# A change to a kernel

A Trainium2 kernel in raw Bass. Each change is traced through the code before it is run; then its result is given, and at the end why.

## The inputs

From the reference program:

~~~python
D_MODEL = 1024
BATCH = 1
SEQ = 256
DEPTH = 2
DEC_BATCH = 8
DEC_SEQ = 8
PAST_LEN = 2048
PAGE_SIZE = 128
HEAD_DIM = 64
N_HEADS = 8
N_KV_HEADS = 2
GROUP = N_HEADS // N_KV_HEADS
ATTN_DIM = N_HEADS * HEAD_DIM
KV_DIM = N_KV_HEADS * HEAD_DIM
WINDOW = 128
ATTN_SCALE = HEAD_DIM ** -0.5
CONV_DIM = 256
CONV_WIDTH = 3
N_MEM = 256
MEM_HEADS = 4
MEM_DIM = MEM_HEADS * HEAD_DIM
N_BRANCH = 3
IN_DIM = ATTN_DIM + 2 * KV_DIM + 3 * CONV_DIM + MEM_DIM + N_BRANCH * D_MODEL
D_FF = 2816
N_EXPERTS = 8
TOP_K = 2
N_DENSE = (DEPTH + 1) // 2
N_MOE = DEPTH // 2
ALPHA = (2 * DEPTH) ** 0.25
BETA = (8 * DEPTH) ** -0.25
LN_EPS = 1e-5
kernel_name = "hybrid_swa_sink_shortconv_memxattn_moe_deepnorm_step"
~~~

The reference program's inputs, by name, type and shape:

~~~text
x_prompt: float32 [1, 256, 1024]
x_sample: float32 [8, 8, 1024]
mem_prompt: float32 [1, 256, 1024]
cache_win_k: float32 [2, 8, 128, 2, 64]
cache_win_v: float32 [2, 8, 128, 2, 64]
cache_conv: float32 [2, 8, 2, 256]
cache_mem_k: float32 [2, 8, 256, 4, 64]
cache_mem_v: float32 [2, 8, 256, 4, 64]
w_in: float32 [2, 1024, 4864]
conv_w: float32 [2, 3, 256]
sink: float32 [2, 8]
p_attn: float32 [2, 512, 1024]
p_conv: float32 [2, 256, 1024]
p_mem: float32 [2, 256, 1024]
w_o: float32 [2, 1024, 1024]
w_mem_k: float32 [2, 1024, 256]
w_mem_v: float32 [2, 1024, 256]
ln1_g: float32 [2, 1024]
ln1_b: float32 [2, 1024]
ln2_g: float32 [2, 1024]
ln2_b: float32 [2, 1024]
ffn_w_gate: float32 [1, 1024, 2816]
ffn_w_up: float32 [1, 1024, 2816]
ffn_w_down: float32 [1, 2816, 1024]
router_w: float32 [1, 1024, 8]
router_b: float32 [1, 8]
exp_w_gate: float32 [1, 8, 1024, 2816]
exp_w_up: float32 [1, 8, 1024, 2816]
exp_w_down: float32 [1, 8, 2816, 1024]
~~~

## The kernel

This version passes the check below. Parts that the changes do not touch are left out, as marked.

~~~python
from contextlib import ExitStack
import concourse.bass as bass
from concourse import mybir
F32 = mybir.dt.float32
F32R = mybir.dt.float32r
BF16 = mybir.dt.bfloat16
I32 = mybir.dt.int32
U32 = mybir.dt.uint32
ALU = mybir.AluOpType
ACT = mybir.ActivationFunctionType
AX = mybir.AxisListType.X
P = 128
D = 1024
KD = D // P
# ... lines 15 to 18 left out
T = NP + NS
HD = 64
NEG = -1.0e30
SCALE = HD ** -0.5
ALPHA = 4 ** 0.25
EPS = 1e-5
FF = 2816
NBLK = FF // 256
# ... lines 27 to 34 left out
HI_RING = 3
HALVES = (slice(0, UNIT // 2), slice(UNIT // 2, UNIT))
RING_MOE = 11
AHEAD = HI_RING - 1
# ... lines 39 to 52 left out
STREAM = layer_units(0)[:2] + MEM_UNITS + layer_units(0)[2:] + ffn_units() + layer_units(1)
N_DENSE = len(STREAM)
UNIT_OF = {u: n for n, u in enumerate(STREAM)}
# ... lines 56 to 59 left out
        at, width = HIDDEN[h]
# ... lines 61 to 73 left out
MOE_FIRST = RING_MOE - 3
# ... lines 75 to 114 left out
    after = {0: [], 1: [("event", "memk", 0, 0)], 3: []}
# ... lines 116 to 128 left out
        after[w].sort(key=lambda x: 3 if x[0] == "event" and x[1] != "probs" else order[x[0]])
# ... lines 130 to 164 left out
def build_trunk(nc, A, O):
    with ExitStack() as ctx:
# ... lines 167 to 169 left out
        def at(name, shape, dt, offset):
            words = 1
            for s in shape[1:]:
                words *= s
            assert offset + 4 * words <= end, (name, offset + 4 * words - end)
            return nc.alloc_sbuf_tensor_at(name, shape, dt, offset=offset)
# ... lines 176 to 182 left out
        def sem(name):
            return ctx.enter_context(nc.semaphore(name))
# ... lines 185 to 193 left out
        mean_of = take("mean_of", [P, P])
        mask_win = take("mask_win", [P, 256])
        mask_dec = take("mask_dec", [P, 2, 192])
        vecs = take("vecs", [P, 76])
# ... lines 198 to 200 left out
        small = take("small", [P, 64])
# ... lines 202 to 213 left out
        xh = take("xh", [P, KD, T], F32R)
        xl = take("xl", [P, KD, T], F32R)
        mkT = take("mkT", [P, 2, 2, 256])
        mv = take("mv", [P, 2, 2, 256])
        mix_at = place["at"]
# ... lines 219 to 245 left out
        ustage = at("ustage", [16, 256], F32, mix_at + 4 * 14 * T)
        wstage = at("wstage", [P, NB, P], F32, place["at"] - 4 * 3 * 2048)
        xstage = at("xstage", [P, 3, D], F32, mix_at)
        mstage = at("mstage", [P, 2, D], F32, mix_at + 12288)
        mTh = at("mTh", [P, KD, NP], F32R, oah_at)
        mTl = at("mTl", [P, KD, NP], F32R, oah_at + 8192)
        mtok = at("mtok", [P, 2, 2, 256], F32, mix_at + 36864)
        vstage = at("vstage", [76, P], F32, mix_at + 40960)
        hTh = at("hTh", [P, 22, T], F32R, mix_at)
        hTl = at("hTl", [P, 22, T], F32R, mix_at + 4 * 22 * T)
        silu = at("silu", [P, 2, 2, T], F32, mix_at + 8 * 22 * T)
        hfull = at("hfull", [P, 2, 2, T], F32, mix_at + 8 * 22 * T + 16 * T)
        stats_at = (mix_at + 4 * KD * T, mix_at + 8 * 22 * T)
        stats = [at(f"stats{i}", [P, 6, T], F32, stats_at[i]) for i in range(2)]
        S1, S2, SQ, SHIFT, MU = 0, 1, 2, 4, 5
        POOL_TILES = (1, 2, 3, 4)
# ... lines 262 to 267 stand in the diff
        xtokh = take("xtokh", [P, 2, D], F32R)
        xtokl = take("xtokl", [P, 2, D], F32R)
        xsam = take("xsam", [P, D], F32R)
        xel = take("xel", [P, KD, 2 * P], F32R)
        acc = take("acc", [P, 3, D])
# ... lines 273 to 276 left out
        ygh = take("ygh", [P, 2, D], F32R)
        ygl = take("ygl", [P, 2, D], F32R)
# ... lines 279 to 291 left out
        stat = take("stat", [P, 3, 4])
        total_i = take("total_i", [P, 1], I32)
        moe_end = place["at"]
        place["at"] = small_at
        chosenb = take("chosenb", [P, 3, NE], BF16)
# ... lines 297 to 302 stand in the diff
        rank_of = at("rank_of", [P, P], BF16, uout_at + 256)
        rank_sam = at("rank_sam", [64, P], BF16, uout_at + 512)
        rw = at("rw", [P, KD, NE], F32, uout_at + 768)
        place["at"] = moe_end
        yraw = [nc.alloc_sbuf_tensor_at(f"yraw{j}", [P, D], F32, offset=ygh_at + 4 * D * j) for j in range(2)]
        place_tmp, place_row, share = top[:, :, 0:2], top[:, :, 2:4], top[:, :, 4:6]
        place_idx, token_idx, rank_e, limit = topi[:, :, 0:2], topi[:, :, 2:4], chosen, cnt[:, 0:1]
        row_at = [rows_at + 4 * D * i for i in range(5)] + [rows_at]
        rows = [nc.alloc_sbuf_tensor_at(f"rows{i}", [P, D], F32, offset=o) for i, o in enumerate(row_at)]
        slots_in = [nc.alloc_sbuf_tensor_at(f"slots_in{j}", [P, D], F32, offset=rows_at + 4 * D * j) for j in range(2)]
        ybuf = nc.dram_tensor("ybuf", (ROUNDS * NE * P, D), F32).ap()
# ... lines 314 to 316 left out
        yout = at("yout", [P, 3, D], F32, scratch_at)
        junk = at("junk", [P, 3, D], F32, scratch_at + 4 * 3 * D)
# ... lines 319 to 324 left out
        gain = at("gain", [P, D], F32, ring_at + 4 * UNIT)
        shift = at("shift", [P, D], F32, ring_at + 4 * UNIT + 4 * D)
        low_moe = low + [at(f"low{s}", [P, UNIT], F32R, ext_at + 4 * UNIT * (s - RING))
                         for s in range(RING, RING_MOE)]
        ps = ctx.enter_context(nc.psum_tensor("ps", [P, 8, 512], F32))
# ... lines 330 to 336 stand in the diff
        DOWN_BANK = (4, 5, 6, 7, 0, 1, 2, 3)
        ld = [sem(f"loaded{s}") for s in range(RING_MOE)]
        hi_done = sem("hi_done")
        lo_done = sem("lo_done")
        unit_done = sem("unit_done")
# ... lines 342 to 382 left out
        resid = sem("resid")
        first_mm = sem("first_mm")
        first_cp = sem("first_cp")
        shifted = sem("shifted")
# ... lines 387 to 391 left out
        mean_mm = sem("mean_mm")
        mean_cp = sem("mean_cp")
        var_done = sem("var_done")
        centered = sem("centered")
        squared = sem("squared")
        fold_mm = sem("fold_mm")
        var_mm = sem("var_mm")
        rstd_mm = sem("rstd_mm")
# ... lines 400 to 405 stand in the diff
        xl_done = sem("xl_done")
        ff_silu = sem("ff_silu")
        ff_h = sem("ff_h")
        ff_hi = sem("ff_hi")
# ... lines 410 to 464 left out
        START = [(bank, k % 3, 4 * (k // 3)) for k, bank in enumerate((2, 3, 4, 5, 6, 7))]
# ... lines 466 to 469 left out
        def wait_out(eng, l, tile):
            unit, last, mids = OUT_SIGNAL[tile]
            if last:
                eng.wait_ge(unit_done, UNIT_OF[layer_units(l)[unit]] + 1)
# ... lines 474 to 480 left out
        def attention_out(j):
# ... lines 482 to 489 left out
            parts = []
# ... lines 491 to 528 left out
        def _(sp):
# ... lines 530 to 535 left out
            for n, u in enumerate(STREAM):
# ... lines 537 to 542 left out
                if n >= RING:
                    sp.wait_ge(unit_done, n - RING + 1)
# ... lines 545 to 554 left out
            def expert_unit(e, m):
                unit = EXPERT[m % NX]
                s = (m + MOE_FIRST) % RING_MOE
                if unit[0] == "d":
                    i = unit[1]
                    src = A["exp_w_down"][0][expert(e), 256 * i:256 * i + 256, :]
                    sp.dma_start(tiled(raw_moe[s], D), src.rearrange("o (k p) n -> p (o k) n", p=P)).then_inc(ld[s], 16)
# ... lines 562 to 565 left out
            def pair_of_experts(step, before=0, first=False, final=False):
# ... lines 567 to 571 left out
                for m in range(2, NPAIR if final else NPAIR + 2):
# ... lines 573 to 587 left out
                    sp.wait_ge(unit_done, step * NPAIR + (N_DENSE - RING_MOE + m + 1))
# ... lines 589 to 613 left out
        def _(pool):
            steps = [0]
            def link(ins):
                steps[0] += 1
                ins.then_inc(pchain, 1)
                pool.wait_ge(pchain, steps[0])
# ... lines 620 to 662 left out
            def sums(L):
                st = stats[L % 2]
# ... lines 665 to 680 left out
            for l in range(2):
# ... lines 682 to 723 left out
                if l == 0:
                    pool.wait_ge(pv_mm, NJ)
                    pool.wait_ge(ff_silu, 1)
# ... lines 727 to 730 left out
            pool.wait_ge(unit_done, N_DENSE)
# ... lines 732 to 765 left out
        def _(act):
            def hi(n):
                if n >= N_DENSE:
                    hi_moe(0, n - N_DENSE)
                    return
                act.wait_ge(ld[n % RING], LD_VALUE[n])
                if n >= HI_RING:
                    act.wait_ge(unit_done, n - HI_RING + 1)
                act.activation(high[n % HI_RING][:, columns(n)], raw[n % RING][:, columns(n)], ACT.Copy).then_inc(hi_done, 1)
            def hi_moe(step, m):
                s = (m + MOE_FIRST) % RING_MOE
                act.wait_ge(ld[s], step * LDX_STEP + (LD_BASE[s] + 16 * (m // RING_MOE + 1)))
                act.wait_ge(unit_done, step * NPAIR + (N_DENSE + m - HI_RING + 1))
                act.activation(high[(N_DENSE + m) % HI_RING][:, :], raw_moe[s][:, :], ACT.Copy).then_inc(hi_done, 1)
            def start_part(k):
                act.wait_ge(start_tr, k + 1)
                bank, t, f = START[k]
                t0, tn = TILES[t]
                src = ps[:, bank, :].rearrange("p (f t) -> p f t", t=P)[:, :, 0:tn]
                act.activation((xh if k < X_STARTS else mTh)[:, f:f + 4, t0:t0 + tn], src, ACT.Copy).then_inc(start_hi, 1)
            for h, done in ((0, first_hi), (1, hi_done)):
# ... lines 787 to 789 left out
                act.activation(high[0][:, HALVES[h]], raw[0][:, HALVES[h]], ACT.Copy).then_inc(done, 1)
            hi(1)
            act.wait_ge(const, CONSTS)
            def memory():
                for n, u in enumerate(MEM_UNITS):
                    hi(UNIT_OF[u] + AHEAD)
                    if n in (1, 2):
                        l = n - 1
                        act.wait_ge(mkT_tr, l + 1)
                        act.activation(mkT[:, l, :, :], ps[:, 4 + l, :].rearrange("p (a m) -> p a m", m=256),
                                       ACT.Copy).then_inc(mkT_cp, 1)
            def event_copy(l, e):
                kind, g, r = e
                act.wait_ge(tr_mm, l * N_EVENTS + EVENT_NO[e] + 1)
                if kind == "memk":
                    act.activation(mem_kT[:, 2 * r:2 * r + 2, :, :],
                                   ps_tr[:, :, :].rearrange("p b (a m) -> p b a m", m=256), ACT.Copy).then_inc(tr_cp, 1)
                elif kind == "kvtok":
# ... lines 808 to 811 left out
                    act.activation(uext[:, :, NP + 2:].rearrange("p f (b t) -> p f b t", t=TS + 2)[:, :, :, 0:2],
                                   ps_tr[:, 0, 384:416].rearrange("p (f b r) -> p f b r", f=2, r=2),
                                   ACT.Copy).then_inc(tr_cp, 1)
                elif kind == "conv":
                    act.activation(uout[:, :], ps_tr[0:18, 0, 0:256], ACT.Copy).then_inc(tr_cp, 1)
                elif kind == "wink":
                    act.activation(win_kT[:, :, :], ps_tr[:, :, :].rearrange("p b (s m) -> p (b s) m", m=P),
                                   ACT.Copy).then_inc(tr_cp, 1)
                else:
# ... lines 821 to 823 left out
                    if jk == "smem":
                        act.activation(pT[:, :, 0:128], ps_tr[:, :, 0:128], ACT.Copy).then_inc(tr_cp, 1)
                    elif jk == "pmem" or (jk == "pwin" and ji[0] == 1):
                        act.activation(pT[:, :, :], ps_tr[:, :, :], ACT.Copy).then_inc(tr_cp, 1)
                    elif jk == "pwin":
                        act.activation(pT[:, 0, :], ps_tr[:, 0, :], ACT.Copy).then_inc(tr_cp, 1)
                    else:
                        act.activation(pT[:, 0, :], ps_tr[:, 0, :], ACT.Copy)
                        act.activation(pT[0:64, 1, :], ps_tr[0:64, 1, :], ACT.Copy).then_inc(tr_cp, 1)
            def exps(l, j):
# ... lines 834 to 842 left out
                for g in range(n):
                    src, scale = (sc, 1.0) if win else (ps_sc, SCALE)
                    last = act.activation(sc[:, g, 0:w], src[:, g, 0:w], ACT.Exp, bias=small[:, 8 + g:9 + g],
                                          scale=scale, accum_out=small[:, 16 + g:17 + g])
# ... lines 847 to 849 left out
            def by_token(l, j):
                act.wait_ge(pvt_mm, 2 * l + JOBS[j][1] + 1)
                act.activation(otok[:, :], ps[:, 3, 0:256], ACT.Copy).then_inc(pvt_cp, 1)
# ... lines 853 to 857 left out
            def z_copy(l, f):
# ... lines 859 to 871 left out
                elif f < 2:
                    p = f
                    act.wait_ge(zeroed, 2 * l + 2)
                    act.activation(qmT[:, p, :], src[:, 0:NP], ACT.Copy)
                    for a in range(2):
                        h = slice(64 * a, 64 * a + 64)
                        last = act.activation(qm_diag[h, p, :, (2 * p + a) * 8:(2 * p + a) * 8 + 8],
                                              src[h, NP:T].rearrange("p (b t) -> p b t", t=8), ACT.Copy)
                else:
# ... lines 881 to 884 left out
                    last = act.activation(gate[:, g, :], src, ACT.Tanh, scale=0.5)
                last.then_inc(z_cp, 1)
            def first_mean(L):
                act.wait_ge(first_mm, L + 1)
                act.activation(stats[L % 2][:, SHIFT, :], ps[:, FIRST, 0:T], ACT.Copy, scale=4.0).then_inc(first_cp, 1)
            def square(L, f):
                if f < 2:
                    act.wait_ge(shifted, 2 * L + f + 1)
                else:
# ... lines 894 to 910 stand in the diff
                for f in range(KD):
                    act.wait_ge(normed, KD * L + f + 1)
                    g, b = vecs[:, vec + f:vec + f + 1], vecs[:, vec + 16 + f:vec + 17 + f]
                    out, done = (x, x_done) if not split else (xh, xh_done) if f < 2 else (x, x_full)
                    act.activation(out[:, f, :], sq[:, f, :], ACT.Identity, scale=g, bias=b).then_inc(done, 1)
                    if split and f >= 3:
                        rounded(f - 1)
                if split:
                    rounded(KD - 1)
            def mixer(l):
                units = layer_units(l)
                for i, u in enumerate(units):
                    n = UNIT_OF[u]
                    hi(n + AHEAD)
                    if u[0] == "z":
# ... lines 926 to 929 left out
                        if i == BETWEEN_TILES:
                            continue
                        if u[2] == 9:
                            act.wait_ge(conv_done, l + 1)
                            act.activation(och[:, :, :], hbc[:, 4:6, :], ACT.Copy).then_inc(och_done, 1)
                    if l == 0 and i == 0:
                        for k in range(X_STARTS, len(START)):
                            start_part(k)
                        continue
# ... lines 939 to 949 left out
                    if u[0] == "pattn":
                        for f in range(4 * u[2], 4 * u[2] + 4):
                            act.wait_ge(merge_done, l * len(MERGES) + MERGE_NO[("pattn", f)] + 1)
                            act.activation(xh[:, f, :], merged[:, f, :], ACT.Copy, scale=0.5).then_inc(mh_done, 1)
                    if u[0] == "wo" and u[2] >= 1:
                        if u[2] == 1:
# ... lines 956 to 966 stand in the diff
                    if half == 1:
                        act.wait_ge(unit_done, UNIT_OF[("fg", 0, i)] + 1)
                        if i >= 2:
                            act.wait_ge(ff_h, i - 1)
                        act.activation(silu[:, i % 2, :, :], ps[:, 4 * (i % 2):4 * (i % 2) + 2, 0:T], ACT.Silu).then_inc(ff_silu, 1)
            act.wait_ge(ff_h, NBLK)
            act.activation(hTh[:, 2 * NBLK - 2:2 * NBLK, :], hfull[:, (NBLK - 1) % 2, :, :], ACT.Copy).then_inc(ff_hi, 1)
            for i in range(NDOWN):
                hi(UNIT_OF[("fd", 0, i)] + AHEAD)
# ... lines 976 to 981 left out
            layer_norm(1, True, 32)
            mixer(1)
            layer_norm(2, False, 8)
            def xtok_hi(k):
                t, half = k % 3, slice(512 * (k // 3), 512 * (k // 3) + 512)
                act.wait_ge(xt_mm, k + 1)
                if t < 2:
                    act.activation(xtokh[:, t, half], ps[:, XT_BANK[k], :], ACT.Copy).then_inc(xt_hi, 1)
                else:
                    act.activation(xsam[:, half], ps[:, XT_BANK[k], :], ACT.Copy).then_inc(xt_hi, 1)
            def gathered(first, c, bank=7, scale=1.0 / ALPHA):
                act.wait_ge(gath_mm, first + (c + 1))
                act.activation(xeh[:, 2 * c:2 * c + 2, :], ps[:, bank, :].rearrange("p (f s) -> p f s", s=2 * P),
                               ACT.Copy, scale=scale).then_inc(xe_hi, 1)
            def hidden_hi(at, h):
                tiles = HIDDEN[h][1] // P
                act.wait_ge(e_tr, at + (h + 1))
                act.activation(heh[:, HID_TILE[h]:HID_TILE[h] + tiles, :],
                               ps[:, 6, 0:P * tiles].rearrange("p (f s) -> p f s", s=P), ACT.Copy).then_inc(e_hi, 1)
            act.wait_ge(rt_mm, 1)
            act.wait_ge(ld_const, CONST_LOADS + 32)
            act.activation(logitT[:, :], ps[0:NE, 0, 0:T], ACT.Identity, bias=rb[:, 0:1]).then_inc(rt_bias, 1)
# ... lines 1004 to 1007 left out
            def residual(k):
                half = slice(512 * (k // 3), 512 * (k // 3) + 512)
                act.wait_ge(xt_lo, k + 1)
                act.activation(acc[:, k % 3, half], ps[:, XT_BANK[k], :], ACT.Copy, scale=ALPHA).then_inc(acc_cp, 1)
# ... lines 1012 to 1020 left out
            act.activation(row_f[:, 2:3], eps[:, 0:1], ACT.Copy).then_inc(e_silu, 1)
            def pair_of_experts(step, before=0, first=False, final=False):
                act.activation(row_f[:, 3:4], eps[:, 0:1], ACT.Silu)
                for m in range(NPAIR):
# ... lines 1025 to 1027 left out
                    if n in SILU_AT:
                        h = SILU_AT[n]
                        act.activation(sil[:, h % 2, 0:HIDDEN[h][1]], ps[:, 2 + h % 2, 0:HIDDEN[h][1]],
                                       ACT.Silu).then_inc(e_silu, 1)
# ... lines 1032 to 1035 left out
                    if n == NX - 1 and not final:
                        act.wait_ge(unit_done, step * NPAIR + (N_DENSE + m + 1))
                        if not first:
                            act.wait_ge(y_stored, before * 32 + 16 * (j + 1))
                        act.activation(yraw[j][:, :], ps[:, 0:2, :].rearrange("p b n -> p (b n)"), ACT.Copy).then_inc(y_out, 1)
                    if n == NX - 1 and final:
                        act.wait_ge(unit_done, step * NPAIR + (N_DENSE + m + 1))
                        act.wait_ge(y_stored, before * 32 + 16 * (j + 1))
                        act.wait_ge(slot_cp, 3)
                        for h in LAST_PARTS[j]:
                            act.activation(ygh[:, j, h], ps[:, 0:2, :].rearrange("p b n -> p (b n)")[:, h], ACT.Copy,
                                           scale=gs[:, j:j + 1]).then_inc(y_hi, 1)
# ... lines 1048 to 1055 left out
            def total_of(t):
                act.wait_ge(acc_done, t + 4)
                act.activation(yout[:, t, :], acc[:, t, :], ACT.Copy, accum_out=stat[:, t, 0:1]).then_inc(sum_done, 1)
            def deviation(t):
# ... lines 1060 to 1063 left out
                act.activation(stat[:, t, 3:4], stat[:, t, 2:3], ACT.Sqrt, scale=1.0 / D, bias=eps[:, 0:1]).then_inc(sdev_done, 1)
# ... lines 1065 to 1071 left out
        def _(dve):
            links = [0]
            def link(ins):
                links[0] += 1
                ins.then_inc(chain, 1)
                dve.wait_ge(chain, links[0])
            def lo_moe(step, m):
                s = (m + MOE_FIRST) % RING_MOE
                dve.wait_ge(hi_done, step * NPAIR + (N_DENSE + m + 1))
                dve.tensor_tensor(low_moe[s][:, :], raw_moe[s][:, :],
                                  high[(N_DENSE + m) % HI_RING][:, :].bitcast(F32), ALU.subtract).then_inc(lo_done, 1)
            def lo(n):
                if n >= N_DENSE:
                    lo_moe(0, n - N_DENSE)
                    return
                dve.wait_ge(hi_done, n + 1)
                cols = columns(n)
                dve.tensor_tensor(low[n % RING][:, cols], raw[n % RING][:, cols],
                                  high[n % HI_RING][:, cols].bitcast(F32), ALU.subtract).then_inc(lo_done, 1)
            def start_part(k):
                bank, t, f = START[k]
# ... lines 1093 to 1096 left out
                dve.tensor_tensor(low_part[:, f:f + 4, t0:t0 + tn], src,
                                  high_part[:, f:f + 4, t0:t0 + tn].bitcast(F32), ALU.subtract).then_inc(start_lo, 1)
            for h, (before_it, done) in enumerate(((first_hi, first_lo), (hi_done, lo_done))):
# ... lines 1100 to 1102 left out
                dve.tensor_tensor(low[0][:, HALVES[h]], raw[0][:, HALVES[h]],
                                  high[0][:, HALVES[h]].bitcast(F32), ALU.subtract).then_inc(done, 1)
            lo(1)
            def masks():
# ... lines 1107 to 1111 left out
                for bg in range(2):
                    first, last_key = row_f[:, 2:3], row_f[:, 3:4]
# ... lines 1114 to 1119 left out
            def memory():
                for n, u in enumerate(MEM_UNITS):
# ... lines 1122 to 1124 left out
                    dve.wait_ge(unit_done, UNIT_OF[u] + 1)
# ... lines 1126 to 1128 left out
                dve.tensor_copy(vecs[:, :], ps[:, 7, 0:76]).then_inc(vconst, 1)
                dve.wait_ge(start_lo, X_STARTS)
                link(dve.tensor_tensor(x[:, :, :], xh[:, :, :].bitcast(F32), xl[:, :, :].bitcast(F32), ALU.add))
            def scores(l, j):
# ... lines 1133 to 1135 left out
                if kind in ("smem", "pmem"):
# ... lines 1137 to 1139 left out
                    dve.tensor_scalar(small[:, 8:8 + n], small[:, 0:n], -SCALE, None, ALU.mult).then_inc(sc_cp, 1)
# ... lines 1141 to 1161 left out
                dve.tensor_tensor(v(12), v(8), nsink, ALU.subtract).then_inc(sc_cp, 1)
            def normalise(l, j):
# ... lines 1164 to 1170 left out
                dve.tensor_tensor(sc[:, 0:n, 0:w], sc[:, 0:n, 0:w],
                                  small[:, 20:20 + n].unsqueeze(2).to_broadcast([P, n, w]), ALU.mult).then_inc(probs, 1)
# ... lines 1173 to 1200 left out
            def merge(l, kind, f):
                out = ps[:, out_bank(l, OUT_NO[(kind, f)]), 0:T]
                wait_out(dve, l, (kind, f))
                if kind == "pconv":
                    dve.scalar_tensor_tensor(merged[:, f, :], gate[:, f, :], 1.0, out,
                                             ALU.add, ALU.mult).then_inc(merge_done, 1)
                else:
                    link(dve.scalar_tensor_tensor(gate[:, f, :], gate[:, f, :], 1.0, out, ALU.add, ALU.mult))
                    dve.tensor_tensor(merged[:, f, :], merged[:, f, :], gate[:, f, :], ALU.add).then_inc(merge_done, 1)
            def merged_lo(l, f):
                dve.wait_ge(mh_done, KD * l + f + 1)
                dve.scalar_tensor_tensor(xl[:, f, :], merged[:, f, :], 0.5, xh[:, f, :].bitcast(F32),
                                         ALU.mult, ALU.subtract).then_inc(ml_done, 1)
            def shift_first(L):
                dve.wait_ge(first_cp, L + 1)
                for f in range(2):
                    dve.tensor_tensor(x[:, f, :], x[:, f, :], stats[L % 2][:, SHIFT, :], ALU.subtract).then_inc(shifted, 1)
            def centre_late(L, f):
                if f == KD - 1:
                    dve.wait_ge(squared, KD * L + KD)
                dve.tensor_tensor(x[:, f, :], x[:, f, :], stats[L % 2][:, MU, :], ALU.subtract).then_inc(centered_late, 1)
            def shift_ahead(L, f):
                dve.scalar_tensor_tensor(x[:, f, :], x[:, f, :], ALPHA, stats[L % 2][:, SHIFT, :], ALU.mult, ALU.subtract
                                         ).then_inc(ahead, 1)
            def add_out(L, f, out):
                if f < 2:
                    dve.scalar_tensor_tensor(x[:, f, :], x[:, f, :], ALPHA, out, ALU.mult, ALU.add).then_inc(resid, 1)
                else:
                    dve.wait_ge(ahead, 6 * L + f - 1)
                    dve.tensor_tensor(x[:, f, :], x[:, f, :], out, ALU.add).then_inc(resid, 1)
# ... lines 1231 to 1236 stand in the diff
                link(dve.tensor_tensor(fold_sq, fold_mean, fold_mean, ALU.mult))
                dve.wait_ge(var_mm, L + 1)
                dve.tensor_tensor(fold_dev, ps[:, FOLD_SQ, 0:FOLD], fold_sq, ALU.subtract).then_inc(var_done, 1)
                dve.wait_ge(std_done, L + 1)
# ... lines 1241 to 1253 stand in the diff
                    if f < 2:
                        dve.wait_ge(x_new, 2 * L + f + 1)
                    dve.wait_ge(xh_done, KD * L + f + 1)
                    dve.tensor_tensor(xl[:, f, :], x[:, f, :], xh[:, f, :].bitcast(F32), ALU.subtract).then_inc(xl_done, 1)
                for f in range(KD):
                    normal(f)
                    if 2 <= f < 2 + len(OWN_TILES) - 1:
                        centre_late(L, OWN_TILES[f - 1])
                    if vec is None:
# ... lines 1263 to 1270 stand in the diff
                                                 vecs[:, vec + 16 + f:vec + 17 + f].to_broadcast([P, T]), ALU.mult, ALU.add
                                                 ).then_inc(x_new, 1)
                    if f == 0:
                        low_part(0)
                if vec is not None:
                    low_part(KD - 2)
                    low_part(KD - 1)
            def mixer(l):
                pending = None
                for i, u in enumerate(layer_units(l)):
                    if u[0] == "pattn":
                        for f in range(4 * u[2], 4 * u[2] + 4):
                            merge(l, "pattn", f)
                            if f == 1:
                                lo(UNIT_OF[u] + AHEAD)
# ... lines 1286 to 1288 left out
                        if u[2] == 1:
                            lo(UNIT_OF[u] + AHEAD)
# ... lines 1291 to 1315 left out
                    if u == ("z", l, 9):
                        dve.wait_ge(och_done, l + 1)
                        dve.tensor_tensor(ocl[:, :, :], hbc[:, 4:6, :], och[:, :, :].bitcast(F32), ALU.subtract).then_inc(ocl_done, 1)
                        dve.wait_ge(ocl_done, l + 1)
                    if u[0] == "wo":
                        if u[2] == 1:
                            shift_first(2 * l)
                            shift_ahead(2 * l, 2)
                            shift_ahead(2 * l, 3)
                        residual(l, 2 * u[2])
                        if u[2] == 1:
                            shift_ahead(2 * l, 4)
# ... lines 1328 to 1343 stand in the diff
                lo(UNIT_OF[("fu", 0, i)] + AHEAD)
                dve.wait_ge(ff_silu, i + 1)
                dve.wait_ge(unit_done, UNIT_OF[("fu", 0, i)] + 1)
                if i >= 2:
                    dve.wait_ge(ff_lo, i - 1)
                dve.tensor_tensor(hfull[:, i % 2, :, :], silu[:, i % 2, :, :],
                                  ps[:, 4 * (i % 2) + 2:4 * (i % 2) + 4, 0:T], ALU.mult).then_inc(ff_h, 1)
            ffn_low(NBLK - 1)
            for i in range(NDOWN):
                lo(UNIT_OF[("fd", 0, i)] + AHEAD)
# ... lines 1354 to 1359 left out
                if part == 2:
                    dve.wait_ge(down_mm, p + 1)
                    add_out(1, 2 * p, ps[:, DOWN_BANK[2 * p], 0:T])
                    dve.wait_ge(unit_done, UNIT_OF[("fd", 0, i)] + 1)
# ... lines 1364 to 1370 left out
            def xtok_lo(k):
                t, half = k % 3, slice(512 * (k // 3), 512 * (k // 3) + 512)
                dve.wait_ge(xt_hi, k + 1)
                if t < 2:
                    dve.tensor_tensor(xtokl[:, t, half], ps[:, XT_BANK[k], :], xtokh[:, t, half].bitcast(F32),
                                      ALU.subtract).then_inc(xt_lo, 1)
                else:
                    dve.tensor_tensor(xsam[64:128, half], ps[64:128, XT_BANK[k], :], xsam[64:128, half].bitcast(F32),
                                      ALU.subtract).then_inc(xt_lo, 1)
# ... lines 1380 to 1385 left out
            dve.tensor_tensor(pair[:, :, 0:1], top[:, :, 1:2], top[:, :, 0:1], ALU.subtract).then_inc(rt_diff, 1)
# ... lines 1387 to 1409 left out
            def gate_columns(step):
# ... lines 1411 to 1414 left out
                dve.tensor_tensor(gsplit[:, :, :, 1], gcur[:, :, :], gsplit[:, :, :, 0].bitcast(F32),
                                  ALU.subtract).then_inc(gc_done, 1)
            def tokens_lo(first, c, bank=7, scale=1.0 / ALPHA):
                dve.wait_ge(xe_hi, first + (c + 1))
                dve.scalar_tensor_tensor(xel[:, 2 * c:2 * c + 2, :], ps[:, bank, :].rearrange("p (f s) -> p f s", s=2 * P), scale,
                                         xeh[:, 2 * c:2 * c + 2, :].bitcast(F32), ALU.mult, ALU.subtract).then_inc(xe_lo, 1)
# ... lines 1421 to 1472 left out
            def hidden_lo(at, h):
# ... lines 1474 to 1476 left out
                dve.tensor_tensor(hel[:, to, :], ps[:, 6, 0:P * tiles].rearrange("p (f s) -> p f s", s=P),
                                  heh[:, to, :].bitcast(F32), ALU.subtract).then_inc(e_lo, 1)
            dve.wait_ge(acc_cp, 6)
            def pair_of_experts(step, before=0, first=False, final=False, next_final=False):
                for m in range(NPAIR):
                    j, n = divmod(m, NX)
                    at = step * 12 + 6 * j
                    for h in MULT_AT.get(n, ()):
                        width = HIDDEN[h][1]
                        dve.wait_ge(e_silu, at + (h + 2))
                        dve.wait_ge(unit_done, step * NPAIR + (N_DENSE + NX * j + LAST_UNIT["u", h] + 1))
# ... lines 1488 to 1529 left out
            def last_add(g):
                half = slice(512 * (g % 2), 512 * (g % 2) + 512)
# ... lines 1532 to 1559 left out
        def _(pe):
            def product(out, wh, wl, ah, al, first, last):
                pe.matmul(out, wh, ah, start=first, stop=False)
                pe.matmul(out, wl, ah, start=False, stop=False)
                return pe.matmul(out, wh, al, start=False, stop=last)
# ... lines 1565 to 1567 left out
            def start_part(k):
                bank, t, f0 = START[k]
# ... lines 1570 to 1579 left out
            def memory():
                pe.wait_ge(start_lo, len(START))
                for n, u in enumerate(MEM_UNITS):
                    wh, wl = weights(UNIT_OF[u])
# ... lines 1584 to 1593 left out
                    last.then_inc(unit_done, 1)
# ... lines 1595 to 1733 left out
            def free_bank(l, q):
# ... lines 1735 to 1738 left out
                    return
                kind, f = OUTS[q - 5 if q in MEM_LAST else q - 3]
                if kind == "z":
                    pe.wait_ge(z_cp, l * 38 + f + 1)
                elif kind == "wo":
# ... lines 1744 to 1755 stand in the diff
                    done = pe.matmul(ps[32 * g:32 * g + 32, bank, 0:FOLD], mean_of[:, 0:32], tile[:, FOLD * g:FOLD * g + FOLD],
                                     start=first, stop=last)
                return done
            def first_sums(L):
                st = stats[L % 2]
                pe.wait_ge(summed, 5 * L + 5)
                mean_tile(MEAN[L], st[:, S1, :], True, False)
# ... lines 1763 to 1769 stand in the diff
                fold_tile(FOLD_MEAN, x[:, KD - 2, :], False, False)
                pe.wait_ge(squared, KD * L + KD - 1)
                fold_tile(FOLD_SQ, st[:, SQ + KD % 2, :], False, False)
                pe.wait_ge(resid, KD * L + KD)
                fold_tile(FOLD_MEAN, x[:, KD - 1, :], False, True).then_inc(fold_mm, 1)
# ... lines 1775 to 1782 stand in the diff
                    last = pe.matmul(rstd[:, g, :], mean_of[r, :], fold_rstd[r, :],
                                     start=True, stop=True)
                last.then_inc(rstd_mm, 1)
            def first_two_units(n):
                parts = [weights(n), weights(n + 1)]
                for k in range(KD):
                    pe.wait_ge(xl_done, KD + k + 1)
                    for q in range(4):
                        wh, wl = parts[q // 2]
                        c = slice(256 * k + 128 * (q % 2), 256 * k + 128 * (q % 2) + 128)
                        if k == 0 and q < 3:
                            free_bank(1, q)
                        last = product(ps[:, out_bank(1, q), 0:T], wh[:, c], wl[:, c], xh[:, k, :], xl[:, k, :],
                                       k == 0, k == KD - 1)
                        if k == KD - 1:
                            last.then_inc(unit_done if q % 2 else out_mm, 1)
            def mixer(l):
                for i, u in enumerate(layer_units(l)):
                    n = UNIT_OF[u]
                    if n == 0:
                        pe.wait_ge(first_lo, 1)
                        wh, wl = high[0], low[0]
                    else:
                        wh, wl = weights(n)
# ... lines 1807 to 1857 left out
                    if l == 0 or i > 1:
                        last.then_inc(unit_done, 1)
                    if l == 0 and i == 0:
# ... lines 1861 to 1863 left out
                        continue
                    if l == 0 and i == 1:
                        memory()
                    for work in SLOTS.get(i, ()) if i != BETWEEN_TILES else ():
                        if work[0] == "pv":
                            values(l, work[1])
                        elif work[0] == "turn":
                            turn_values(l, work[1])
                        elif work[0] == "event":
                            event(l, work[1:])
# ... lines 1874 to 1891 stand in the diff
                    n = UNIT_OF[(kind, 0, i)]
                    wh, wl = weights(n)
                    if i >= 2 and half == 0:
# ... lines 1895 to 1900 stand in the diff
                    last.then_inc(unit_done, 1)
            for i in range(NDOWN):
                n = UNIT_OF[("fd", 0, i)]
                wh, wl = weights(n)
                p, (k0, k1) = i // 3, DOWN_K[i % 3]
                pe.wait_ge(ff_lo, k1 // 2)
                if i % 3 == 0 and p in (0, 2):
                    pe.wait_ge(ff_h, NBLK - 1 if p == 0 else NBLK)
                for f in (2 * p, 2 * p + 1):
                    if f == KD - 1 and k1 == KF:
                        first_sums(1)
                    for k in range(k0, k1):
                        c = slice(256 * (k - k0) + 128 * (f % 2), 256 * (k - k0) + 128 * (f % 2) + 128)
                        last = product(ps[:, DOWN_BANK[f], 0:T], wh[:, c], wl[:, c], hTh[:, k, :], hTl[:, k, :],
# ... lines 1915 to 1919 left out
                last.then_inc(unit_done, 1)
# ... lines 1921 to 1984 left out
            def scatter(out, g, j, first, last):
                half = slice(512 * (g % 2), 512 * (g % 2) + 512)
# ... lines 1987 to 1996 left out
            def pair_of_experts(step, before=0, first=False, final=False):
                for m in range(NPAIR):
# ... lines 1999 to 2002 left out
                    wh, wl = high[(N_DENSE + m) % HI_RING], low_moe[(m + MOE_FIRST) % RING_MOE]
# ... lines 2004 to 2036 left out
                    last.then_inc(unit_done, 1)
# ... lines 2038 to 2106 left out
~~~

## The check

Each version is built for the chip and then run in the instruction-level simulator with its race detector on. The run must end, and the outputs must be finite and agree with the reference within bounds. A version can fail by a data race, a semaphore race, a deadlock, NaN or inf, wrong values, a read of memory that it has not written, or a refusal by the build. The simulator fills memory that was never written with NaN and refuses most reads of bytes that still belong to an earlier tile.

## Change 1, to the kernel above

~~~diff
--- before.py
+++ after.py
@@ -262,6 +262,10 @@
         OWN_TILES = (0, 5, 6, 7)
         KEEP_BUSY = 2
         FOLD = T // 4
+        TV = T + 2
+        vh = at("vh", [P, KD, TV], F32R, mix_at + 8 * KD * T)
+        vl = at("vl", [P, KD, TV], F32R, mix_at + 8 * KD * T + 4 * KD * TV)
+        rscale = stats[0][:, S1, :]
         fold_mean, fold_sq, fold_dev, fold_rstd = (std[:, FOLD * i:FOLD * i + FOLD] for i in range(4))
         place["at"] = scratch_at
         rows_at = place["at"]
@@ -297,6 +301,7 @@
         pcur = take("pcur", [P, 3, 2])
         gcur = take("gcur", [P, 3, 2])
         gsplit = take("gsplit", [P, 3, 2, 2], F32R)
+        fix = small[:, 40:48].rearrange("p (q c) -> p q c", c=2)
         cnt = take("cnt", [P, 4])
         assert place["at"] <= small_at + 256
         ones = at("ones", [P, P], BF16, uout_at)
@@ -330,7 +335,7 @@
         ps_sc = ps[:, 4:6, :].rearrange("p b (s w) -> p (b s) w", w=256)
         ps_tr = ps[:, 6:8, :]
         FIRST, BUSY, FOLD_SQ, FOLD_MEAN = 4, 5, 6, 7
-        MEAN = (3, 0, 3)
+        MEAN = (ps[:, BUSY, FOLD:FOLD + T], ps[:, 0, 0:T], ps[:, 3, 0:T])
         rstd = ps[:, 4:8, 0:FOLD]
         def by_fold(tile):
             return tile.rearrange("p (g c) -> p g c", c=FOLD)
@@ -400,6 +405,10 @@
         std_done = sem("std_done")
         rstd_done = sem("rstd_done")
         normed = sem("normed")
+        v_hi = sem("v_hi")
+        v_lo = sem("v_lo")
+        rscale_done = sem("rscale_done")
+        fixed = sem("fixed")
         xh_done = sem("xh_done")
         x_new = sem("x_new")
         x_done = sem("x_done")
@@ -894,17 +903,31 @@
                     act.wait_ge(resid, KD * L + f + 1)
                     act.wait_ge(sq_summed, 5 * L + max(f - 2, 1))
                 act.activation(stats[L % 2][:, SQ + f % 2, :], x[:, f, :], ACT.Square).then_inc(squared, 1)
+            def v_columns():
+                act.activation(vh[:, :, T:T + 1], vecs[:, 0:8].unsqueeze(2), ACT.Copy, scale=-1.0)
+                act.activation(vh[:, :, T + 1:T + 2], vecs[:, 16:24].unsqueeze(2), ACT.Copy).then_inc(v_hi, 1)
+            def v_high(f):
+                act.wait_ge(shifted if f < 2 else resid, f + 1)
+                act.activation(vh[:, f, 0:T], x[:, f, :], ACT.Copy, scale=vecs[:, f:f + 1]).then_inc(v_hi, 1)
             def layer_norm(L, split, vec):
                 sq = sq_dense
                 if L in (0, 2):
                     act.wait_ge(dma_mid, 16 * (4 + 20 * (L // 2 + 1)))
                 act.activation(row_f[:, 2:3], eps[:, 0:1], ACT.Sqrt)
                 square(L, KD - 2)
+                if L == 0:
+                    v_high(KD - 2)
                 square(L, KD - 1)
+                if L == 0:
+                    v_high(KD - 1)
                 act.wait_ge(var_done, L + 1)
                 act.activation(fold_dev, fold_dev, ACT.Sqrt, bias=eps[:, 0:1]).then_inc(std_done, 1)
                 act.wait_ge(mean_mm, L + 1)
-                act.activation(stats[L % 2][:, MU, :], ps[:, MEAN[L], 0:T], ACT.Copy).then_inc(mean_cp, 1)
+                act.activation(stats[L % 2][:, MU, :], MEAN[L], ACT.Copy).then_inc(mean_cp, 1)
+                if L == 0:
+                    hi(UNIT_OF[("fg", 0, 0)] + AHEAD)
+                    act.wait_ge(rstd_mm, 1)
+                    act.activation(by_fold(rscale), rstd, ACT.Copy, scale=float(D)).then_inc(rscale_done, 1)
                 def rounded(f):
                     act.wait_ge(x_full, (KD - 2) * L + f - 1)
                     act.activation(xh[:, f, :], x[:, f, :], ACT.Copy).then_inc(xh_done, 1)
@@ -956,11 +979,24 @@
                             first_mean(2 * l)
                         square(2 * l, 2 * u[2] - 2)
                         square(2 * l, 2 * u[2] - 1)
+                        if l == 0 and u[2] == 1:
+                            v_columns()
+                        if l == 0:
+                            v_high(2 * u[2] - 2)
+                            v_high(2 * u[2] - 1)
             mixer(0)
             layer_norm(0, True, 0)
             for i in range(NBLK):
                 for half in range(2):
-                    hi(UNIT_OF[("fg" if half == 0 else "fu", 0, i)] + AHEAD)
+                    if i + half > 0:
+                        hi(UNIT_OF[("fg" if half == 0 else "fu", 0, i)] + AHEAD)
+                    if i == 0:
+                        if half == 1:
+                            for m in range(2):
+                                act.wait_ge(fixed, m + 1)
+                                last = act.activation(silu[:, 0, m, :], silu[:, 0, m, :], ACT.Silu, bias=fix[:, m, 1:2])
+                            last.then_inc(ff_silu, 1)
+                        continue
                     if half == 0 and i >= 1:
                         act.wait_ge(ff_h, i)
                         act.activation(hTh[:, 2 * i - 2:2 * i, :], hfull[:, (i - 1) % 2, :, :], ACT.Copy).then_inc(ff_hi, 1)
@@ -1231,6 +1267,16 @@
             def residual(l, f):
                 wait_out(dve, l, ("wo", f))
                 add_out(2 * l, f, ps[:, out_bank(l, OUT_NO[("wo", f)]), 0:T])
+            def v_low_columns():
+                dve.wait_ge(v_hi, 1)
+                dve.scalar_tensor_tensor(vl[:, :, T:T + 1], vecs[:, 0:8].unsqueeze(2), -1.0,
+                                         vh[:, :, T:T + 1].bitcast(F32), ALU.mult, ALU.subtract)
+                dve.tensor_tensor(vl[:, :, T + 1:T + 2], vecs[:, 16:24].unsqueeze(2),
+                                  vh[:, :, T + 1:T + 2].bitcast(F32), ALU.subtract).then_inc(v_lo, 1)
+            def v_low(f):
+                dve.wait_ge(v_hi, f + 2)
+                dve.scalar_tensor_tensor(vl[:, f, 0:T], x[:, f, :], vecs[:, f:f + 1], vh[:, f, 0:T].bitcast(F32),
+                                         ALU.mult, ALU.subtract).then_inc(v_lo, 1)
             def layer_norm(L, vec):
                 dve.wait_ge(fold_mm, L + 1)
                 link(dve.tensor_copy(fold_mean, ps[:, FOLD_MEAN, 0:FOLD]))
@@ -1241,13 +1287,16 @@
                 dve.reciprocal(fold_rstd, fold_dev).then_inc(rstd_done, 1)
                 dve.wait_ge(mean_cp, L + 1)
                 centre_late(L, OWN_TILES[0])
-                dve.wait_ge(rstd_mm, L + 1)
+                dve.wait_ge(rscale_done if L == 0 else rstd_mm, L + 1)
                 sq = sq_dense
                 def normal(f):
                     if f in POOL_TILES:
                         dve.wait_ge(centered, len(POOL_TILES) * L + POOL_TILES.index(f) + 1)
                     else:
                         dve.wait_ge(centered_late, len(OWN_TILES) * L + OWN_TILES.index(f) + 1)
+                    if L == 0:
+                        dve.tensor_tensor(sq[:, f, :], x[:, f, :], rscale, ALU.mult).then_inc(normed, 1)
+                        return
                     dve.scalar_tensor_tensor(by_fold(sq[:, f, :]), by_fold(x[:, f, :]), float(D), rstd, ALU.mult, ALU.mult
                                              ).then_inc(normed, 1)
                 def low_part(f):
@@ -1263,8 +1312,12 @@
                         continue
                     if f == 2:
                         low_part(1)
+                    if f == 2 and L == 0:
+                        v_low(KD - 1)
                     if f >= 4:
                         low_part(f - 2)
+                    if f == 5 and L == 0:
+                        lo(UNIT_OF[("fg", 0, 0)] + AHEAD)
                     if f < 2:
                         dve.wait_ge(normed, KD * L + f + 1)
                         dve.scalar_tensor_tensor(x[:, f, :], sq[:, f, :], vecs[:, vec + f:vec + f + 1],
@@ -1328,16 +1381,40 @@
                             shift_ahead(2 * l, 5)
                         if u[2] == 2:
                             shift_ahead(2 * l, 6)
+                        if l == 0 and u[2] == 3:
+                            for f in range(4, KD - 1):
+                                v_low(f)
                         residual(l, 2 * u[2] + 1)
                         if u[2] == 2:
                             shift_ahead(2 * l, 7)
+                        if l == 0 and u[2] == 2:
+                            v_low_columns()
+                            for f in range(4):
+                                v_low(f)
             mixer(0)
             layer_norm(0, 0)
             def ffn_low(i):
                 dve.wait_ge(ff_hi, i + 1)
                 dve.tensor_tensor(hTl[:, 2 * i:2 * i + 2, :], hfull[:, i % 2, :, :],
                                   hTh[:, 2 * i:2 * i + 2, :].bitcast(F32), ALU.subtract).then_inc(ff_lo, 1)
-            for i in range(NBLK):
+            def first_hidden():
+                dve.wait_ge(unit_done, UNIT_OF[("fu", 0, 0)] + 1)
+                link(dve.tensor_copy(fix, ps[:, 0:4, T:TV]))
+                for q, t in enumerate((silu[:, 0, 0, :], silu[:, 0, 1, :], hfull[:, 0, 0, :], hfull[:, 0, 1, :])):
+                    link(dve.scalar_tensor_tensor(t, stats[0][:, MU, :], fix[:, q, 0:1], ps[:, q, 0:T], ALU.mult, ALU.add))
+                    last = dve.tensor_tensor(t, t, rscale, ALU.mult)
+                    if q < 2:
+                        last.then_inc(fixed, 1)
+                    if q == 1:
+                        lo(UNIT_OF[("fu", 0, 0)] + AHEAD)
+                link(last)
+                dve.wait_ge(ff_silu, 1)
+                for m in range(2):
+                    last = dve.scalar_tensor_tensor(hfull[:, 0, m, :], hfull[:, 0, m, :], fix[:, 2 + m, 1:2], silu[:, 0, m, :],
+                                                    ALU.add, ALU.mult)
+                last.then_inc(ff_h, 1)
+            first_hidden()
+            for i in range(1, NBLK):
                 lo(UNIT_OF[("fg", 0, i)] + AHEAD)
                 if i >= 1:
                     ffn_low(i - 1)
@@ -1744,12 +1821,12 @@
                     pe.wait_ge(resid, 16 * l + f + 1)
                 else:
                     pe.wait_ge(merge_done, l * len(MERGES) + MERGE_NO[(kind, f)] + 1)
-            def mean_tile(bank, tile, first, last):
-                return pe.matmul(ps[:, bank, 0:T], mean_of[:, :], tile, start=first, stop=last)
+            def mean_tile(out, tile, first, last):
+                return pe.matmul(out, mean_of[:, :], tile, start=first, stop=last)
             def first_mean(L):
                 pe.wait_ge(resid, KD * L + 2)
                 for f in range(2):
-                    last = mean_tile(FIRST, x[:, f, :], f == 0, f == 1)
+                    last = mean_tile(ps[:, FIRST, 0:T], x[:, f, :], f == 0, f == 1)
                 last.then_inc(first_mm, 1)
             def fold_tile(bank, tile, first, last):
                 for g in range(4):
@@ -1763,7 +1840,7 @@
                 fold_tile(FOLD_MEAN, st[:, S1, :], True, False)
                 pe.wait_ge(sq_summed, 5 * L + 5)
                 fold_tile(FOLD_SQ, st[:, S2, :], True, False)
-            def layer_norm(L):
+            def last_sums(L):
                 st = stats[L % 2]
                 pe.wait_ge(resid, KD * L + KD - 1)
                 mean_tile(MEAN[L], x[:, KD - 2, :], False, False)
@@ -1775,8 +1852,12 @@
                 pe.wait_ge(squared, KD * L + KD)
                 fold_tile(FOLD_SQ, st[:, SQ + (KD - 1) % 2, :], False, True).then_inc(var_mm, 1)
                 mean_tile(MEAN[L], x[:, KD - 1, :], False, True).then_inc(mean_mm, 1)
+            def layer_norm(L):
+                last_sums(L)
                 for k in range(KEEP_BUSY):
-                    mean_tile(BUSY, st[:, S1, :], True, True)
+                    mean_tile(ps[:, BUSY, 0:T], stats[L % 2][:, S1, :], True, True)
+                spread(L)
+            def spread(L):
                 pe.wait_ge(rstd_done, L + 1)
                 for g in range(4):
                     r = slice(32 * g, 32 * g + 1)
@@ -1874,18 +1955,26 @@
                         else:
                             scores(l, work[1])
             pe.wait_ge(const, CONSTS)
+            def first_hidden(k, q):
+                wh, wl = parts[q // 2]
+                c = slice(256 * k + 128 * (q % 2), 256 * k + 128 * (q % 2) + 128)
+                return product(ps[:, q, 0:TV], wh[:, c], wl[:, c], vh[:, k, :], vl[:, k, :], k == 0, k == KD - 1)
             mixer(0)
-            layer_norm(0)
             parts = [weights(UNIT_OF[(kind, 0, 0)]) for kind in ("fg", "fu")]
-            for k in range(KD):
-                pe.wait_ge(xl_done, k + 1)
-                for half in range(2):
-                    wh, wl = parts[half]
-                    for m in range(2):
-                        c = slice(256 * k + 128 * m, 256 * k + 128 * m + 128)
-                        last = product(ps[:, 2 * half + m, 0:T], wh[:, c], wl[:, c], xh[:, k, :], xl[:, k, :],
-                                       k == 0, k == KD - 1)
-                    if k == KD - 1:
+            pe.wait_ge(resid, KD - 1)
+            pe.wait_ge(v_lo, 2)
+            first_hidden(0, 0)
+            first_hidden(0, 2)
+            last_sums(0)
+            first_hidden(0, 3)
+            first_hidden(0, 1)
+            for k in range(1, KD):
+                pe.wait_ge(v_lo, k + 2)
+                for q in range(4):
+                    last = first_hidden(k, q)
+                    if k == 1 and q == 1:
+                        spread(0)
+                    if k == KD - 1 and q % 2 == 1:
                         last.then_inc(unit_done, 1)
             for i in range(1, NBLK):
                 for half, kind in enumerate(("fg", "fu")):
@@ -1895,6 +1984,8 @@
                         pe.wait_ge(ff_h, i - 1)
                     order = [(m, k) for m in range(2) for k in range(KD)]
                     for m, k in order:
+                        if i == 1 and half == 0 and m == 0:
+                            pe.wait_ge(xl_done, k + 1)
                         c = slice(256 * k + 128 * m, 256 * k + 128 * m + 128)
                         last = product(ps[:, 4 * (i % 2) + 2 * half + m, 0:T], wh[:, c], wl[:, c],
                                        xh[:, k, :], xl[:, k, :], k == 0, k == KD - 1)
~~~

### Trace

1. Hunks in order.
   - `TV = T + 2`, `vh`/`vl` in the mix area, `rscale` aliasing `stats[0][:, S1, :]`.
   - `fix` over `small[:, 40:48]`.
   - `MEAN[0]` moves from bank 3 to bank 5, columns `FOLD:FOLD+T`.
   - Semaphores `v_hi`, `v_lo`, `rscale_done`, `fixed`.
   - ScalarE: `v_columns`, `v_high`, `rscale` copy, earlier `hi`, SiLU of block 0 with a bias.
   - VectorE: `v_low_columns`, `v_low`, normalisation by `rscale`, earlier `lo`, `first_hidden`.
   - TensorE: `last_sums` and `spread` split, `first_hidden` on banks 0..3, `xl_done` wait moved to block 1.

2. Sizes. `START` and `TILES` indicate T = 256 + 64 = 320, so FOLD = 80 and TV = 322 fp32 columns, inside a 512-column bank. `MEAN[0]` is bank 5, columns 80..399. `rstd` is banks 4..7, columns 0..79. Their bytes are disjoint, but bank 5 is now common to both.

3. Mix area, offsets from `mix_at`. `stats[0]` spans 10240..17920, `vh` 20480..30784 and `vl` 30784..41088. `hTl` starts at 28160, so `hTl[:, 0:2]` lands on the tail of `vh`. `ffn_low(0)` waits `ff_hi` 1, which follows `ff_h` 1, which follows `unit_done` of ("fu",0,0), after the last read of `vh`. `hTh[:, 0:2]` covers 0..2560 only. Which mixer buffers hold 20480..41088 when `wo` starts is left out.

4. Does `v_high` read the right x? For f = 0 it waits `shifted` 1, and for f = 4 `resid` 5. `v_low(6)` waits `v_hi` 8, whose producer waited `resid` 7, so the same-engine read after write is covered by a semaphore. `v_low(7)` runs in `layer_norm` at f = 2, after `centre_late` of tile 5 only. Tile 7 is centred at f = 4. Tile 7 is therefore still uncentred, matching `v_high(7)`. GpSimd's centring comes after the mean, hence after `resid` 8 and after `v_low(0..6)` on VectorE.

5. Counts. `v_hi` reaches 1 + 8 = 9 and `v_lo` likewise. TensorE waits 2 for k = 0, 3 for k = 1, 9 for k = 7, matching column step plus tiles in order 0..7.

6. Deadlock? `v_low(7)` lies behind `rscale_done`, which needs `rstd_mm`, which needs `spread(0)`. `spread(0)` is issued at k = 1, q = 1, behind only `v_lo` 3. VectorE supplies that in the mixer. ScalarE's moved `hi(fg0 + 2)` waits `unit_done` = index of fg0, all mixer units, already posted. `hi(fu0 + 2)` needs `unit_done` fg0 + 1, posted at k = 7, q = 1, and the ScalarE call follows its `layer_norm`. `lo(fg0 + 2)` at f = 5 follows that `hi`. No cycle appears in printed lines.

7. Arithmetic. Columns T and T+1 carry -gain and bias. Thus `fix[:, q, 0]` is -W·g and `fix[:, q, 1]` is W·b. `MU * fix0 + ps`, times `rscale`, plus `fix1` equals the product with the normalised x. `rscale` carries the factor D that the old `normal` applied, so the algebra holds.

8. `first_hidden` on VectorE. `fix` is linked before use, each first operation is linked before its in-place multiply, and `fixed` rises to 2 for q = 0, 1. ScalarE waits 1 and 2. The q = 3 multiply is linked before `hfull` is reused. `ff_silu` rises once for block 0, so `i + 1` = 2 fits block 1.

9. Banks 0..3. `resid` 7 leaves only the wo 7 output unread. TensorE writes banks 0 and 2 first, and 3 and 1 after `last_sums` waits `resid` 8. `out_bank` is left out, so the bank of wo 7 is not visible. Block 1 writes bank 4 after `xl_done` 1, which implies `normed`, `rscale_done` and the completed reading of `rstd`.

10. Is bank 5 ordered between the mean read and `spread`? ScalarE issues:
   - `activation(fold_dev, ..., Sqrt ...).then_inc(std_done, 1)`
   - `act.wait_ge(mean_mm, L + 1)`
   - `activation(stats[L % 2][:, MU, :], MEAN[L], ACT.Copy).then_inc(mean_cp, 1)`

   VectorE waits `std_done`, runs `reciprocal(...).then_inc(rstd_done, 1)`, and only afterwards waits `mean_cp`. TensorE's `spread` waits only `rstd_done`, then writes `rstd[:, g, :]`; g = 1 is bank 5, columns 0..79, all 128 partitions.

11. What could close it? `rstd_done` descends from the Sqrt, which precedes the mean copy on ScalarE. The copy's own signal, `mean_cp`, is not waited by TensorE. The TensorE waits between are `v_lo` 3 (posted in the mixer) and `rstd_done`. Neither descends from `mean_cp`. In the old code the mean was in bank 3 while `rstd` used 4..7, so this missing wait had no common bank to expose it.

12. Does it matter with disjoint columns? The Trainium skill's PSUM page says two engines in the same bank and 32-partition quadrant at once collide, even at disjoint columns, and that guarding must be by bank and quadrant. The accumulation bits are unharmed: the mean group stopped before `start=True` in bank 5 clears them, and data stay. Only simultaneous access is the hazard.

13. How close in time? Between `last_sums` and `spread` stand `first_hidden(0,3)`, `(0,1)`, `(1,0)`, `(1,1)`: 12 matmuls of 322 columns, about 1.6 µs at one column per 2.4 GHz cycle. The chain VectorE subtract, ScalarE Sqrt, mean copy is roughly 1 µs. The copy probably ends first, but no semaphore states it. A judgement by ordering flags it; a judgement by overlap in time or by bytes may not.

14. Remaining places. `rscale` overwrites S1 after `rstd_mm`, later than its TensorE reads, and the `BUSY` reads of S1 are gone for L = 0. `fix` columns 40..47 are clear of the printed `small` scratch up to 20 + n. The F32R operands are written as F32R by ScalarE and VectorE.

15. Weighing. The one fault in printed lines is the unordered use of bank 5 by ScalarE's mean copy and TensorE's `spread`. No deadlock or wrong arithmetic was found. The forecast is a data race as a PSUM bank conflict, with real doubt because columns differ and usual timing separates the two accesses.

Verdict before the run: it fails with a data race (chance of passing: 45 in 100).

### Result

The version failed with a data race.

~~~text
PsumBankConflict: PSUM bank conflict (core 0): PE WRITE(ps) and the earlier Activation READ(ps) both use PSUM bank 5, partitions 0-31, and nothing orders them: the earlier instruction is Activation instruction #205 and engine PE is only synchronized with Activation instructions through #204.
Prior Instruction I-2747 : ACT Activation wait:S[mean_mm]>=1 out=[dt.float32@stats0_123_set+1600:[[1920, 128], [1, 320]]] in=[dt.float32@ps_set+2640:[[4096, 128], [1, 320]], 0, 1, 0] func=ActivationFunctionType.Copy  update:S[mean_cp]++1
Current Instruction I-9757 :  PE Matmult out=[dt.float32@ps_set+2560:[[4096, 128], [1, 80]]] in=[dt.float32@std_75_set+10480:[[320, 1], [1, 80]], dt.float32@mean_of_66_set+4096:[[128, 1], [1, 128]]] start_tensor_calc=True stop_tensor_calc=True tile_size=(32, 128) tile_position=(32, 0) 
~~~

## Trying a fix

Steps 10 and 11 found this fault. Activation instruction #205 is the `MEAN[0]` copy from bank 5 that posts `mean_cp`; the PE write to `ps` is `spread(0)` at g = 1. Synchronisation through #204 stops at the Sqrt, so `spread(0)` must wait for `mean_cp` 1.

~~~diff
--- before.py
+++ after.py
@@ -1859,4 +1859,6 @@
                 spread(L)
             def spread(L):
+                if L == 0:
+                    pe.wait_ge(mean_cp, 1)
                 pe.wait_ge(rstd_done, L + 1)
                 for g in range(4):
~~~

The wait orders every write of `spread(0)` after the ScalarE read of bank 5. The copy needs only `var_done` and `mean_mm`, both reachable before `spread(0)`, so no cycle arises. The other norms keep their mean in banks 0 and 3, outside `rstd`. Later increments of `mean_cp` follow the counted one on ScalarE. The remaining risk is a second fault in left-out buffer placements or in the block 0 arithmetic, which this stop may have hidden; passing is likely. Chance of passing: 85 in 100.

The patched version passed the check.

The run confirms that the reported conflict is gone and that the wait closes no cycle; the patched version was not run on a chip. The patch cures the fault and keeps the whole change. It gives up the overlap of the g = 0 write, in bank 4, with the copy. "`spread(0)` must wait" is too strong: VectorE's wait for `mean_cp` placed before the `reciprocal` would also order it.

## Why change 1 failed

The deciding rule is the one the message applies: accesses by two engines to one PSUM bank and quadrant need an order, disjoint columns or not. The Trainium skill's PSUM page agrees. In the kernel before the change the same wait was missing, but the mean lay in bank 3, away from banks 4 to 7.

On a chip an actual overlap would raise a collision and can corrupt the read; whether this timing reaches overlap is not run.

The trace in hindsight. The forecast before the first run was right, and for the reported cause. One detail of step 4 was false and played no part in the failure: `v_low(KD - 1)` runs after `centre_late` of tile 0 too, issued before the loop, and not of tile 5 only; its conclusion that tile 7 is still uncentred there holds. Step 6's "behind only `v_lo` 3" was also too narrow: `spread(0)` stands behind the waits in `last_sums` too, and itself waits for `rstd_done`. None of these needs `v_low(7)`, so the absence of a cycle holds. The result settles step 2's sizes (320 and 80) and step 12's doubt over disjoint columns: the check does object. Step 13's times were an estimate, with no printed fp32 matmul rate; the check tests order, so they carry no weight. Step 9 (`out_bank`), step 3 (mixer buffers), step 4 (GpSimd's centring) and step 14 (other uses of `small`) rested on left-out lines; the patched version's pass shows that the simulator found no fault there. No second fault showed.

To carry over. When a change moves a PSUM result into a bank that another engine later writes, check by bank and quadrant that the writer waits on a signal that follows the last read itself; a signal from an instruction issued before that read does not cover it.
